# A change to a kernel

A Trainium2 kernel in raw Bass. Each change is traced through the code before it is run; then its result is given, and at the end why.

## The inputs

From the reference program:

~~~python
D_MODEL = 1024
BATCH = 1
SEQ = 256
DEPTH = 4
GRID_W = 64
CTX_LEN = 256
N_MIXERS = 3
N_A = (DEPTH + 2) // 3
N_B = (DEPTH + 1) // 3
N_C = DEPTH // 3
D_FF = 2816
FFN_CONV = 3
A_HEADS = 16
A_KV_HEADS = 4
A_HEAD_DIM = 64
A_WINDOW = 128
A_BLOCK = 128
ROPE_BASE = 10000.0
B_HEADS = 8
B_HEAD_DIM = 128
B_CONV = 3
B_CHUNK = 64
C_HEADS = 4
C_KEY_DIM = 128
C_VAL_DIM = 256
C_GATE_RANK = 16
C_GATE_TAU = 16.0
C_CHUNK = 64
NORM_EPS = 1e-5
DN_ALPHA = (2 * DEPTH) ** 0.25
DN_BETA = (8 * DEPTH) ** -0.25
kernel_name = 'hybrid_interleaved_swa_gdn_gla_prefix_dit'
~~~

The reference program's inputs, by name, type and shape:

~~~text
x: float32 [1, 256, 1024]
c: float32 [1, 1024]
ctx: float32 [1, 256, 1024]
c_ctx: float32 [1024]
ada_w: float32 [4, 1024, 6144]
ada_b: float32 [4, 6144]
ln_g: float32 [4, 2, 1024]
ln_b: float32 [4, 2, 1024]
ffn_w_up: float32 [4, 1024, 5632]
ffn_conv_w: float32 [4, 3, 2816]
ffn_conv_b: float32 [4, 2816]
ffn_w_down: float32 [4, 2816, 1024]
attn_w_qkv: float32 [2, 1024, 1536]
attn_sink: float32 [2, 16]
attn_w_o: float32 [2, 1024, 1024]
gdn_w_in: float32 [1, 1024, 4128]
gdn_conv_w: float32 [1, 3, 3072]
gdn_a_log: float32 [1, 2, 8]
gdn_dt_bias: float32 [1, 2, 8]
gdn_norm_w: float32 [1, 128]
gdn_w_o: float32 [1, 1024, 1024]
gla_w_in: float32 [1, 1024, 3104]
gla_w_gate2: float32 [1, 2, 16, 512]
gla_gate_b: float32 [1, 2, 512]
gla_norm_w: float32 [1, 256]
gla_w_o: float32 [1, 1024, 1024]
~~~

## The kernel

This version passes the check below. Parts that the changes do not touch are left out, as marked.

~~~python
from contextlib import ExitStack, contextmanager
import numpy as np
import concourse.bass as bass
from concourse import mybir
ALU = mybir.AluOpType
ACT = mybir.ActivationFunctionType
AX = mybir.AxisListType
F32 = mybir.dt.float32
F32R = mybir.dt.float32r
U8 = mybir.dt.uint8
P = 128
D = 1024
KT = D // P
CTX = 256
SEQ = 256
TOK = CTX + SEQ
TT = TOK // P
# ... lines 18 to 33 left out
A_HEADS, A_KV, A_HD = 16, 4, 64
A_Q = A_HEADS * A_HD
A_SCALE = A_HD ** -0.5
GRID_W = 64
B_HEADS, B_HD = 8, 128
B_TAIL = 4 * B_HEADS
C_HEADS, C_KD, C_VD, C_RANK, C_TAU = 4, 128, 256, 16, 16.0
C_TAIL = 2 * C_RANK
C_K = C_HEADS * C_KD
# ... lines 43 to 47 left out
CONVW = lambda l, tap: 3 * P + (l * 3 + tap) * FT
CONVB = lambda l: 3 * P + DEPTH * 3 * FT + l * FT
CVEC = 3 * P + DEPTH * 4 * FT
GDNCW = lambda tap: 6 * P + tap * 24
# ... lines 52 to 59 left out
K_ID, K_ONE, K_MEAN, K_TRI, K_TRIB, K_STR, K_STRB, K_ROT, K_AM = [P * i for i in range(9)]
# ... lines 61 to 105 left out
        self.eng, self.own, self.gate = eng, own, gate
        self.at, self.turn = {}, None
    def skip(self, sem, n=1):
        k = sem.name
        self.at[k] = self.at.get(k, 0) + n
    def next(self, sem, n=1):
        self.skip(sem, n)
        v = self.at[sem.name]
        return v if self.turn is None else v + self.turn[0] * self.turn[1][sem.name]
    def step(self):
        self.skip(self.own)
        return 1
    def count(self):
        return self.next(self.own, 0)
# ... lines 120 to 125 left out
        before = dict(self.at)
# ... lines 127 to 134 left out
def build(nc, a, out):
    with ExitStack() as ctx:
        top = [nc.sbuf_base + (-nc.sbuf_base) % 64]
        def sb(name, shape, dt=F32, at=None):
            size = int(np.prod(shape[1:])) * (1 if dt == U8 else 4)
            if at is None:
                at = top[0]
                top[0] += (size + 63) // 64 * 64
            assert at + size <= nc.sbuf_usable_end, (name, at + size)
            return nc.alloc_sbuf_tensor_at(name, shape, dt, offset=at)
        sem = lambda n: ctx.enter_context(nc.semaphore(n))
        banks = ctx.enter_context(nc.psum_tensor("bank", [P, 8, 512], F32))
        bank = [banks[:, i, :] for i in range(8)]
# ... lines 148 to 160 left out
        u_hi = sb("u_hi", [P, KT, TOK], F32R)
        u_lo = sb("u_lo", [P, KT, TOK], F32R)
# ... lines 163 to 173 left out
        gdp = sb("gdp", [P, 2, 2 * B_HEADS])
# ... lines 175 to 180 left out
        AR0 = top[0]
        K4 = 2048
        xin = sb("xin", [P, TT, D], at=AR0)
        rows = sb("rows", [P, ROWT, P], at=AR0 + TT * D * 4)
        msk_f = sb("msk_f", [P, 2 * NL + 1, P], at=AR0 + (TT * D + ROWT * P) * 4)
        ada_0 = sb("ada_0", [P, ADA_SLOTS, UNIT], at=AR0 + 14 * K4)
        xout = sb("xout", [P, 2, D], at=AR0)
        g = sb("g", [P, FT, TOK], at=AR0)
        gs_hi = sb("gs_hi", [P, 4, TOK], F32R, at=AR0 + FT * K4)
        gs_lo = sb("gs_lo", [P, 4, TOK], F32R, at=AR0 + (FT + 4) * K4)
        cv = sb("cv", [P, 2, TOK], at=AR0 + (FT + 8) * K4)
        sT_kept = sb("sT_kept", [P, KT, 30], at=AR0 + (FT + 10) * K4)
        aq = sb("aq", [P, KT, TOK], at=AR0)
# ... lines 194 to 203 stand in the diff
        bo = sb("bo", [P, B_HEADS, TOK], at=AR0 + 24 * K4)
        bg = sb("bg", [P, B_HEADS, TOK], at=ADA0)
        bS = sb("bS", [P, 2, B_HEADS, P], at=LN0)
        bc = sb("bc", [P, 2, TOK], at=LN0)
        bsq = sb("bsq", [P, 2, TOK], at=LN0 + 2 * K4)
        H2 = 2 * B_HEADS
# ... lines 210 to 214 left out
        bt = [[sb(f"b{n}{d}", [P, 4, P], at=U0 + (3 + 6 * d + i) * K4) for i, n in enumerate(("D", "E", "AT", "NL", "TT", "A"))]
              for d in range(2)]
        bT = sb("bT", [P, 4, P], at=U0 + 15 * K4)
        Z0, E0 = AR0, AR0 + 32 * K4
# ... lines 219 to 228 left out
        C_STAGES = C_HEADS * (NL + 2)
        SCAN = {}
        for first, d, hp in ((20, 0, 0), (C_STAGES + 2, 0, 1), (C_STAGES + 20, 1, 0)):
            for st in range(TT):
                SCAN[first + 4 * st] = (d, hp, st)
        state_bank = lambda d, hp, st: (6, 4)[st % 2] if (d, hp) == (1, 1) else 6
        PROJ = [4, 5, 6, 7, 8, 9, 10, 11, 12, 13, 14, 15, 0, 1, 2, 3]
        cq = sb("cq", [P, C_HEADS, TOK], at=AR0)
        ck = sb("ck", [P, C_HEADS, TOK], at=AR0 + 4 * K4)
        cvt = sb("cvt", [P, TT, C_HEADS * C_VD], at=AR0 + 8 * K4)
        cla = sb("cla", [P, TT, 2 * C_K], at=AR0 + 16 * K4)
        cAT = sb("cAT", [P, C_HEADS, TOK], at=AR0 + 24 * K4)
        ckl = sb("ckl", [P, C_HEADS, TT, P], at=AR0 + 28 * K4)
        cqe = sb("cqe", [P, C_HEADS, TOK], at=U0)
# ... lines 243 to 246 left out
        cS = sb("cS", [P, C_HEADS, C_VD], at=LN0)
# ... lines 248 to 253 left out
        cel = sb("cel", [P, C_HEADS, TT], at=LN0 + 6 * K4 + 1536)
# ... lines 255 to 378 left out
        own = {e: sem(f"{e}_step") for e in ("sp", "act", "pe", "dve", "pool")}
        gates = {e: sem(f"{e}_turn") for e in ("sp", "act", "pe", "dve", "pool")}
        q_copied = sem("projection_copied")
        rot_ready = sem("rotated_ready")
        rope_done = sem("rope_done")
        kd_ready = sem("k_ready")
        v_ready = sem("v_ready")
# ... lines 386 to 391 stand in the diff
        pv_done = sem("pv_done")
        oh_ready = sem("o_hi_ready")
        o_ready = sem("o_ready")
        KIND = ["attn", "gdn", "gla", "attn"]
        mixer_units = {"attn": 10, "gdn": 20, "gla": 16}
        unit_of_up = sum(mixer_units[k] for k in KIND) + (LAYERS - 1) * (FT + FT // 2)
        last = lambda l: l == DEPTH - 1
        toks = lambda l: slice(CTX if last(l) else 0, TOK)
        seqs = lambda l: (1,) if last(l) else (0, 1)
        half = lambda s: slice(s * CTX, s * CTX + 256)
        quad = lambda t: t.rearrange("p (a b) -> p a b", a=4)
        ident = con[:, K_ID:K_ID + P]
# ... lines 404 to 410 left out
        def _(eng):
# ... lines 412 to 424 left out
            def load_ada(n):
                if n >= ADA_FIRST + 2:
                    eng.wait_ge(ada_done, sp.next(ada_done))
                src = ada_half(0, n % 2, slice(n // 2 * ADA_N, (n // 2 + 1) * ADA_N))
# ... lines 429 to 432 left out
            for n, w in enumerate((a["gdn_a_log"], a["gdn_dt_bias"])):
                eng.dma_start(gdp[:, n, :], w.rearrange("o d h -> o (d h)").to_broadcast([P, 2 * B_HEADS])).then_inc(s_con, 16)
# ... lines 435 to 456 left out
            for l in range(LAYERS):
# ... lines 458 to 498 left out
                S = last(l)
# ... lines 500 to 520 left out
        def _(eng):
            pool = Engine(eng, own["pool"], gates["pool"])
            unit = [0]
            def split(n=1, pieces=4, ahead=None):
                for _ in range(n):
                    s = unit[0] % 2
                    eng.wait_ge(w_loaded[s], pool.next(w_loaded[s], 16))
                    pool.stand()
                    for q in range(pieces):
                        if ahead:
                            ahead(q)
                        if unit[0] > 0:
                            eng.wait_ge(w_done, pool.next(w_done))
                            pool.stand()
                        src = w_raw[:, s, q * PIECE:(q + 1) * PIECE]
                        eng.tensor_scalar(w_hi[:, q, :], src, 1.0, 0.0, ALU.mult, ALU.add).then_inc(pool.own, pool.step())
                        eng.wait_ge(pool.own, pool.count())
                        pool.stand()
                        eng.tensor_tensor(w_lo[:, q, :], src, w_hi[:, q, :].bitcast(F32), ALU.subtract).then_inc(w_split, 1)
                    pool.skip(w_done, 4 - pieces)
                    unit[0] += 1
            def new_x(l, w, tiles=range(KT)):
                for t in tiles:
                    eng.wait_ge(uhi_ready, pool.next(uhi_ready))
                    T = toks(l)
# ... lines 546 to 573 left out
            def linear_attention():
# ... lines 575 to 578 left out
                for d in range(2):
                    for n in range(C_HEADS * (NL + 2)):
# ... lines 581 to 594 left out
                            part = lambda t: t.rearrange("p (n z b) -> p n z b", z=2, b=b)[:, :, 1 - d, :]
                            ins = eng.tensor_tensor(part(cqf[:, N % 3, :]), part(cq[:, h, :]), part(F), ALU.mult)
                        ins.then_inc(qf_ready, 1)
                        if v >= 2:
                            part = lambda t: t.rearrange("p (n z b) -> p n z b", z=2, b=b)[:, :, d, :]
# ... lines 600 to 605 stand in the diff
                if KIND[l] == "attn":
                    if last(l):
                        split(2, 2)
# ... lines 609 to 614 stand in the diff
                if KIND[l] == "gla":
# ... lines 616 to 626 stand in the diff
                    new_x(l, 0)
                else:
                    split(1, ahead=lambda q: new_x(l, 0, between[q]))
                    split(1)
                pieces = 2 if last(l) else 4
                with pool.loop((FT + FT // 2 - 1) // 2 - (0 if last(l) else 1), {w_loaded[0]: 16, w_loaded[1]: 16, w_done: 8, own["pool"]: 2 * pieces}):
                    split(2, pieces)
                if l + 1 < LAYERS:
                    split(1)
                    if last(l + 1):
                        split(1, 2, ahead=lambda q: new_x(l, 1, tiles_of[q]))
                    else:
                        split(1, ahead=lambda q: new_x(l, 1, between[q]))
        @block.scalar
        def _(eng):
            act = Engine(eng, own["act"], gates["act"])
            def make_u(l_aff, w, l, ada_layer=None):
                S = toks(l)
                for t in range(KT):
# ... lines 646 to 654 left out
                    for s in seqs(l):
                        eng.activation(u32[:, t % 2, half(s)], x[:, t, half(s)], ACT.Identity,
                                                bias=aff[:, l_aff, 2 * w + 1, t, s:s + 1],
                                                scale=aff[:, l_aff, 2 * w, t, s:s + 1]).then_inc(act.own, act.step())
                    eng.wait_ge(act.own, act.count())
                    eng.activation(u_hi[:, t, S], u32[:, t % 2, S], ACT.Copy).then_inc(uhi_ready, 1)
# ... lines 661 to 664 left out
            def upper(s, first=3):
                for q, n in ((2, first), (3, 1)):
# ... lines 667 to 671 left out
                    eng.activation(w_hi[:, q, :], w_raw[:, s, q * PIECE:(q + 1) * PIECE], ACT.Copy).then_inc(w_round, 1)
            def attention(l):
                slot, T = l // 3, toks(l)
                qts = range(T.start // P, TT)
# ... lines 676 to 679 left out
                for n in range(5):
# ... lines 681 to 684 left out
                    for m in range(2):
                        b = bank[(n % 2) * 2 + m]
                        dst, S = (aq[:, 2 * n + m, T], T) if n < 4 else (ak[:, m, :], slice(0, TOK))
                        eng.activation(dst, b[:, S], ACT.Copy).then_inc(q_copied, 1)
                act.skip(w_done, 4)
                eng.wait_ge(rope_done, act.next(rope_done, 10))
                for gi in range(A_KV):
                    for r in (0, 64):
                        ins = eng.activation(akd[r:r + 64, gi, :], ak[64 * (gi % 2):64 * (gi % 2) + 64, gi // 2, :], ACT.Copy)
                        if (gi, r) == (A_KV - 1, 64):
                            ins.then_inc(kd_ready, 1)
# ... lines 696 to 704 stand in the diff
                        for m in range(2):
                            eng.wait_ge(pt_ready, act.next(pt_ready))
                            eng.activation(apt[:, j % 3, m, 0:NK], bank[4 + m][:, 0:NK], ACT.Copy).then_inc(pts_ready, 1)
                    if i < len(pairs):
                        NK = keys(pairs[i][1]) * P
                        es = ast[:, 2, i % 4, :]
# ... lines 711 to 725 stand in the diff
            def delta_net():
                tail_hi()
                for p in range(17):
                    if p < 16:
                        eng.wait_ge(w_done, act.next(w_done, 4))
                    if p < 16 and not 8 <= p < 12:
                        if p in (5, 6, 7, 12):
                            eng.wait_ge(hv_ready, act.next(hv_ready, 2))
                        for m in range(2):
                            j = 2 * PROJ[p] + m
                            eng.activation(bc[:, m, :], bank[(p % 2) * 2 + m][:], ACT.Identity,
                                           scale=vec[:, GDNCW(1) + j:GDNCW(1) + j + 1]).then_inc(conv_c, 1)
# ... lines 738 to 758 left out
                    if p == 1:
                        eng.wait_ge(sm_a, act.next(sm_a))
                        eng.activation(b_e[:], b_ax[:], ACT.Exp, scale=-1.0).then_inc(act.own, act.step())
                        eng.activation(gdp[:, 0, :], gdp[:, 0, :], ACT.Exp).then_inc(act.own, act.step())
# ... lines 763 to 765 left out
                    if p == 4:
                        eng.wait_ge(sm_a, act.next(sm_a, 2))
                        eng.activation(b_negc[:], b_ngc[:], ACT.Exp, scale=-1.0).then_inc(act.own, act.step())
                        eng.activation(b_kd[:], b_kd[:], ACT.Exp).then_inc(act.own, act.step())
                        eng.activation(b_egl[:], bank[6][:, 64:128].rearrange("p (t h) -> p t h", t=TT), ACT.Exp).then_inc(sm_b, 1)
                    if p == 5:
                        for d in range(2):
                            eng.wait_ge(zd_ready, act.next(zd_ready))
                            eng.activation(zN[d][:, 0:1024], zN[d][:, 0:1024], ACT.Exp).then_inc(ze_ready, 1)
                    if p == 6:
                        eng.wait_ge(kk32_ready, act.next(kk32_ready))
                        for m in range(2):
                            eng.activation(kkc[:, :, 16 * m:16 * m + 16].rearrange("p c t -> p t c"),
                                           bank[4 + m][:].rearrange("p (t c) -> p t c", c=32), ACT.Copy).then_inc(kkc_ready, 1)
                eng.wait_ge(sm_a, 6)
                eng.wait_ge(st_zero, act.next(st_zero))
                for s in range(TT):
                    for hg in range(2):
                        first = (s, hg) == (0, 0)
# ... lines 785 to 798 left out
                        for d in range(2):
# ... lines 800 to 805 left out
                            eng.activation(Dm[:], Dm[:], ACT.Exp).then_inc(dt_ready, 1)
                            eng.activation(E[:].rearrange("p a b -> p (a b)"), bank[3 * d][:], ACT.Exp).then_inc(e_ready, 1)
                        for d in range(2):
                            Am = bt[d][5]
                            eng.wait_ge(a_ready, act.next(a_ready))
                            for q in range(2):
                                S, T = slice(64 * q + 32 * d, 64 * q + 32 * d + 32), slice(64 * q + 32 - 32 * d, 64 * q + 64 - 32 * d)
                                ins = eng.activation(Am[T, :, S], quad(bank[3 * d][T, :])[:, :, S], ACT.Copy)
                            ins.then_inc(am_ready, 1)
                        for d in range(2):
                            Am = bt[d][5]
                            S, T = slice(64 * d, 64 * d + 64), slice(64 - 64 * d, 128 - 64 * d)
                            eng.wait_ge(a_ready, act.next(a_ready))
                            eng.activation(Am[T, :, S], quad(bank[3 * d][T, :])[:, :, S], ACT.Copy).then_inc(am_ready, 1)
                eng.wait_ge(ty_ready, act.next(ty_ready, 2))
                eng.wait_ge(bo_ready, 16)
            def linear_attention():
                eng.wait_ge(tail_loaded, act.next(tail_loaded, 16))
                eng.activation(tw_hi[:], ctw[:], ACT.Copy).then_inc(tail_h, 1)
                for n in range(8):
# ... lines 826 to 835 left out
                    if n in (2, 3):
# ... lines 837 to 842 left out
                        for i in range(4):
                            eng.activation(clg[:, i, :], clg[:, i, :], ACT.Exp, scale=-1.0).then_inc(act.own, act.step())
# ... lines 845 to 851 left out
                eng.activation(warm[:], con[:, K_COL:K_COL + 1], ACT.Exp).then_inc(act.own, act.step())
                eng.wait_ge(act.own, act.count())
                for d in range(2):
                    for n in range(C_HEADS * (NL + 2)):
# ... lines 856 to 860 left out
                        if v == 0:
                            if (d, h) > (0, 0):
                                eng.wait_ge(qf_ready, N - 2)
                                eng.wait_ge(kf_ready, (d * C_HEADS + h) * NL - 2)
                            eng.wait_ge(cum_ready, act.next(cum_ready))
                            eng.activation(cb[:, h % 2, :], B, ACT.Copy).then_inc(cb_ready, 1)
                            eng.activation(F, B, ACT.Exp, scale=1.0 / C_TAU).then_inc(f_ready, 1)
# ... lines 868 to 870 left out
                            eng.activation(cel[:, h, :], end, ACT.Exp, scale=1.0 / C_TAU).then_inc(el_ready, 1)
                        elif v == 1:
                            eng.activation(F, F, ACT.Exp, scale=1.0 / C_TAU).then_inc(f_ready, 1)
                        else:
                            part = lambda z: F.rearrange("p (n z b) -> p n z b", z=2, b=LEVELS[NL + 1 - v])[:, :, z, :]
                            eng.activation(part(1 - d), part(1 - d), ACT.Exp, scale=1.0 / C_TAU)
                            eng.activation(part(d), part(d), ACT.Exp, scale=-1.0 / C_TAU).then_inc(f_ready, 1)
                        step = SCAN.get(d * C_STAGES + n - 4)
                        if step and step[0] == 0:
                            _, hp, st = step
                            tk = slice(st * P, (st + 1) * P)
                            eng.wait_ge(od_ready, act.next(od_ready))
                            eng.activation(co[:, 4 * hp:4 * hp + 4, tk], quad(bank[4 + hp][:]), ACT.Copy).then_inc(bo_ready, 1)
# ... lines 884 to 886 left out
            def head_finish(o, heads, dim):
# ... lines 888 to 895 left out
                eng.activation(srow[:], bank[5][:, 0:P], ACT.Sqrt, bias=con[:, K_COL + 2:K_COL + 3],
                               scale=1.0 / dim).then_inc(rt_ready, 1)
                for t in tiles:
                    eng.wait_ge(og2_ready, act.next(og2_ready))
                    eng.activation(u_hi[:, t, :], o[:, t, :], ACT.Copy).then_inc(oh_ready, 1)
# ... lines 901 to 905 left out
            def norm_stats(l, w, ada_layer=None):
                S = toks(l)
# ... lines 908 to 911 left out
                eng.activation(crow[strips, :], bank[STAT[w][0]][strips, 0:P], ACT.Copy, scale=KT / CENTRE[w]).then_inc(cc_ready, 1)
                r0 = act.next(r_ready, 0)
                for i, t in enumerate(SQUARES[w]):
# ... lines 915 to 920 left out
                    eng.activation(sq[:, i % 4, S], x[:, t, S], ACT.Square).then_inc(sq_ready, 1)
# ... lines 922 to 934 left out
            for l in range(LAYERS):
                T = toks(l)
# ... lines 937 to 966 left out
                def up_pair(i, load):
# ... lines 968 to 974 left out
                    for m in range(2):
                        f = i * 2 + m
                        eng.activation(cv[:, m, T], bank[m][:, T], ACT.Identity,
                                       bias=vec[:, bass.ds(f + CONVB(l), 1)],
                                       scale=vec[:, bass.ds(f + CONVW(l, 1), 1)]).then_inc(conv_c, 1)
# ... lines 980 to 1005 left out
                def g_hi(slot, gf, wait):
# ... lines 1007 to 1011 left out
                    eng.activation(gs_hi[:, slot, T], gf, ACT.Copy).then_inc(gs_h, 1)
# ... lines 1013 to 1030 left out
        def _(eng):
# ... lines 1032 to 1051 left out
            def tile_unit(hi, lo, banks, T, between, shared):
                for m in range(2):
                    for k in range(KT):
# ... lines 1055 to 1059 left out
                        for n, (w, v) in enumerate(((w_hi, lo), (w_lo, hi), (w_hi, hi))):
# ... lines 1061 to 1067 left out
            def token_unit(banks):
                for q in range(4):
                    eng.wait_ge(w_split, pe.next(w_split))
                    for k in (2 * q, 2 * q + 1):
                        for t in range(TT):
                            c = (k % 2) * 256
                            for n, (w, v) in enumerate(((w_hi, u_lo), (w_lo, u_hi), (w_hi, u_hi))):
# ... lines 1075 to 1077 left out
            def attention(l):
                slot, T = l // 3, toks(l)
                qts = range(T.start // P, TT)
                def rotate(t, src):
                    if t >= 2:
                        eng.wait_ge(rot_used, pe.next(rot_used))
                    eng.matmul(bank[4 + t % 2][:, 0:SEQ], con[:, K_ROT:K_ROT + P], src, start=True, stop=True).then_inc(rot_ready, 1)
                for n in range(5):
                    column_unit(u_hi, u_lo, (0, 1) if n % 2 == 0 else (2, 3), T if n < 4 else slice(0, TOK),
                                first=(first_tile if l == 0 else u_tile) if n == 0 else None, shared=last(l) and 1 <= n <= 3)
# ... lines 1088 to 1097 left out
                pairs = [(t, qt) for t in range(KT) for qt in qts]
                keys = lambda qt: TT if qt >= 2 else 2
                for i in range(len(pairs) + 4):
                    if i < len(pairs):
                        t, qt = pairs[i]
                        NK = keys(qt) * P
                        if i >= 2:
                            eng.wait_ge(exp_done, pe.next(exp_done))
                        for c in range(0, NK, 256):
                            for m in range(2):
                                r = 64 * m
                                mm = eng.matmul(bank[2 * (i % 2) + m][:, c:c + 256], aq[r:r + 64, t, qt * P:(qt + 1) * P],
                                                akd[r:r + 64, t // 2, c:c + 256], start=True, stop=(qt < 2 or c == 0))
                        if qt >= 2:
                            c = 384 if qt == 2 else 256
                            for m in range(2):
# ... lines 1114 to 1139 stand in the diff
                    if l == 0 and i >= 2 and i % 4 in (2, 3) and (i - 2) // 4 < ADA_BLOCKS - ADA_FIRST // 2:
                        if i == 2:
                            eng.wait_ge(mod_ready, pe.next(mod_ready))
                        elif i % 4 == 2:
                            eng.wait_ge(ada_added, pe.next(ada_added))
                        ada_unit(i % 2, ada_w, i % 2, ada_loaded[i % 2])
                    if l == 0 and i >= 5 and i % 4 == 1:
# ... lines 1147 to 1153 stand in the diff
                i = 0
                for n, tiles in enumerate(heads):
                    for _ in tiles:
                        eng.wait_ge(hs_ready, pe.next(hs_ready))
                        strips(0, bank[5], con[:, K_HOT + 31 - n:K_HOT + 63 - n], sq[:, i % 4, :], i == 0, i == KT - 1).then_inc(hs_used, 1)
                        i += 1
                eng.wait_ge(hs_used, pe.next(hs_used, KT))
                eng.sem_inc(ss_ready, 1)
                eng.wait_ge(hr_ready, pe.next(hr_ready))
                for n in range(4):
# ... lines 1164 to 1169 stand in the diff
                    if 4 + k < heads:
                        factor_rows(4 + k)
                return first
            def linear_attention():
                for n in range(8):
                    if n >= 2:
                        eng.wait_ge(q_copied, pe.next(q_copied, 2))
                    column_unit(u_hi, u_lo, (0, 1) if n % 2 == 0 else (2, 3), slice(0, TOK), first=u_tile if n == 0 else None)
# ... lines 1178 to 1204 left out
                def scan_out(d, hp, st):
                    tl = st if d == 0 else st ^ 1
                    tk = slice(tl * P, (tl + 1) * P)
# ... lines 1208 to 1282 left out
            def delta_net():
# ... lines 1284 to 1328 left out
                for s in range(TT):
                    for hg in range(2):
                        first = (s, hg) == (0, 0)
# ... lines 1332 to 1508 left out
            for t in range(ROWT):
                R = ROWS[t]
                eng.transpose(bank[t][:, 0:R], rows[0:R, t, :], ident[0:R, 0:R]).then_inc(rows_t, 1)
            eng.wait_ge(s_in, pe.next(s_in, 32))
            for t in range(KT):
                if t < ROWT:
                    eng.wait_ge(vec_ready, pe.next(vec_ready))
                for j in range(TT):
                    mm = eng.transpose(bank[t][:, j * P:(j + 1) * P], xin[:, j, t * P:(t + 1) * P], ident)
# ... lines 1518 to 1524 left out
            for l in range(LAYERS):
                T = toks(l)
                seen.clear()
                if KIND[l] == "attn":
                    attention(l)
                if KIND[l] == "gdn":
                    delta_net()
                    head_finish([(h,) for h in range(B_HEADS)])
                if KIND[l] == "gla":
                    linear_attention()
                    head_finish([(2 * h, 2 * h + 1) for h in range(C_HEADS)])
                for n in range(3):
                    if n == 2:
# ... lines 1538 to 1544 stand in the diff
                more = l + 1 < LAYERS
                if l == 0:
                    eng.wait_ge(mod_ready, pe.next(mod_ready))
                def last_tiles(m, inside):
                    if m == 0 and inside:
# ... lines 1550 to 1562 left out
                tile_unit(u_hi, u_lo, (2, 3), T, last_tiles, last(l))
                square_sum(l, 0, 7)
                mean_rows(l, 0)
                if more:
                    if l > 0:
                        eng.wait_ge(sT_ready, pe.next(sT_ready))
                    ada_block_unit(0, first=True)
# ... lines 1570 to 1579 left out
                def up_pair(i, first=None):
                    column_unit(u_hi, u_lo, (0, 1), T, first=first, shared=last(l) and first is None)
# ... lines 1582 to 1589 left out
                    column_unit(u_hi, u_lo, (2, 3), T, shared=last(l))
# ... lines 1591 to 1668 left out
        def _(eng):
# ... lines 1670 to 1673 left out
            def modulation(l, parts=range(6), add=True, by_block=False):
# ... lines 1675 to 1684 left out
                for w in range(2):
                    scale, shift = (aff[:, l, 2 * w + k] for k in (0, 1))
# ... lines 1687 to 1690 left out
                    eng.tensor_scalar(scale, part(3 * w + 1), 1.0, None, ALU.add).then_inc(dve.own, dve.step())
# ... lines 1692 to 1698 left out
                    eng.tensor_tensor(shift, scale, bias, ALU.mult).then_inc(dve.own, dve.step())
                    eng.wait_ge(dve.own, dve.count())
                    eng.tensor_tensor(shift, shift, part(3 * w), ALU.add).then_inc(dve.own, dve.step())
                    eng.tensor_tensor(scale, scale, gain, ALU.mult).then_inc(dve.own, dve.step())
# ... lines 1703 to 1713 left out
            def u_low(l, t):
                S = toks(l)
                eng.wait_ge(uhi_ready, dve.next(uhi_ready))
                eng.tensor_tensor(u_lo[:, t, S], u32[:, t % 2, S], u_hi[:, t, S].bitcast(F32), ALU.subtract).then_inc(u_ready, 1)
# ... lines 1718 to 1731 left out
            def ada_rows():
                eng.wait_ge(ada_done, dve.next(ada_done, 2))
                eng.tensor_copy(arow[:], bank[7][:]).then_inc(ada_copied, 1)
                last_ = slice(2 * ADA_BLOCKS - 2, 2 * ADA_BLOCKS)
# ... lines 1736 to 1738 left out
            def ada_copy(first=False):
                eng.wait_ge(ada_done, dve.next(ada_done, 2))
                dve.stand()
                if not first:
# ... lines 1743 to 1745 left out
            def upper(s):
                for q in (2, 3):
                    eng.wait_ge(w_round, dve.next(w_round))
                    dve.stand()
                    eng.tensor_tensor(w_lo[:, q, :], w_raw[:, s, q * PIECE:(q + 1) * PIECE], w_hi[:, q, :].bitcast(F32),
                                      ALU.subtract).then_inc(w_fourth, 1)
                dve.skip(w_done, 4)
            def attention(l):
                slot, T = l // 3, toks(l)
                qts = range(T.start // P, TT)
                cos, sin = con[:, K_COS:K_COS + SEQ], con[:, K_SIN:K_SIN + SEQ]
                Q = unit_of_up - 10
                for t in range(10):
# ... lines 1759 to 1764 left out
                    eng.tensor_tensor(art[:, t % 2, :], bank[4 + t % 2][:, 0:SEQ], sin, ALU.mult).then_inc(rot_used, 1)
# ... lines 1766 to 1768 left out
                    eng.tensor_tensor(v, v, art[:, t % 2, :], ALU.add).then_inc(rope_done, 1)
                eng.wait_ge(w_done, dve.next(w_done, 24))
                for t in range(TT):
                    eng.tensor_copy(av[:, t, :], bank[t][:, 0:256]).then_inc(v_ready, 1)
# ... lines 1773 to 1785 stand in the diff
                        eng.wait_ge(score_ready, dve.next(score_ready))
                        eng.tensor_reduce(mx, banks[:, 2 * (i % 2):2 * (i % 2) + 2, 0:keys(qt) * P], AX.X, ALU.max).then_inc(dve.own, dve.step())
                        eng.wait_ge(dve.own, dve.count())
                        eng.scalar_tensor_tensor(nm, mx, -A_SCALE, nsink[:, slot, 2 * t:2 * t + 2], ALU.mult, ALU.min).then_inc(dve.own, dve.step())
                        eng.wait_ge(dve.own, dve.count())
                        eng.tensor_tensor(es, sink[:, slot, 2 * t:2 * t + 2], nm, ALU.add).then_inc(nm_ready, 1)
# ... lines 1792 to 1807 stand in the diff
                        n = ADA_FIRST // 2 + (i - 5) // 4
                        eng.wait_ge(ada_turned, dve.next(ada_turned))
                        dve.skip(ada_turned, -1)
                        mod_add(l, n * 4, n * 4 + 4, bank[7][:, 0:8]).then_inc(ada_added, 1)
# ... lines 1812 to 1814 left out
            def tail_low():
                eng.wait_ge(tail_h, dve.next(tail_h))
                eng.tensor_tensor(tw_lo[:], tw[:], tw_hi[:].bitcast(F32), ALU.subtract).then_inc(tail_ready, 1)
            def conv(cb, b, w0, w2, S):
                v3 = lambda t, lo, hi: t.rearrange("p (s n) -> p s n", s=2)[:, S[0]:S[-1] + 1, lo:hi]
# ... lines 1820 to 1825 left out
            def z_row(d, i):
                J = slice(0, i) if d == 0 else slice(i + 1, 16)
# ... lines 1828 to 1833 left out
            def z_sum(d, i):
                J = slice(0, i) if d == 0 else slice(i + 1, 16)
# ... lines 1836 to 1840 left out
            def z_product(out, left, right, i):
                tmp = ztmp[:].rearrange("p a b -> p (a b)").rearrange("p (i k j) -> p i k j", i=4, k=16)
                eng.wait_ge(dve.own, dve.count())
                eng.tensor_tensor(tmp, right.unsqueeze(1).to_broadcast([P, 4, 16, 16]),
                                  left[:, i:i + 4, :].unsqueeze(2).to_broadcast([P, 4, 16, 16]), ALU.mult).then_inc(dve.own, dve.step())
                eng.wait_ge(dve.own, dve.count())
                eng.tensor_reduce(out[:, :, i:i + 4].rearrange("p k i -> p i k"), tmp, AX.X, ALU.add).then_inc(dve.own, dve.step())
            def z_level(d, stage):
                N, U = (t[d][:, 0:1024].rearrange("p (i j) -> p i j", j=32) for t in (zN, zT))
                a, b = (slice(0, 16), slice(16, 32)) if d == 0 else (slice(16, 32), slice(0, 16))
# ... lines 1851 to 1858 left out
            def z_decays():
# ... lines 1860 to 1866 left out
                for d in range(2):
                    N = zN[d][:, 0:1024]
                    v = N.rearrange("p (i j) -> p i j", j=32)
                    eng.tensor_tensor(v, zg[:, d].unsqueeze(1).to_broadcast([P, 32, 32]), zg[:, d].unsqueeze(2).to_broadcast([P, 32, 32]),
                                      ALU.subtract).then_inc(dve.own, dve.step())
# ... lines 1872 to 1927 left out
            def root_inverted():
                eng.wait_ge(rt_ready, dve.next(rt_ready))
                eng.reciprocal(srow[:], srow[:]).then_inc(hf_ready, 1)
# ... lines 1931 to 2066 left out
            def linear_attention():
# ... lines 2068 to 2070 left out
                eng.tensor_tensor(tw_lo[:], ctw[:], tw_hi[:].bitcast(F32), ALU.subtract).then_inc(tail_ready, 1)
                eng.wait_ge(tail_done, dve.next(tail_done))
                eng.tensor_copy(clow[0:C_TAIL, :], bank[7][0:C_TAIL, :]).then_inc(low_ready, 1)
                for i in range(8):
                    t, z = divmod(i, 2)
                    eng.wait_ge(l1_ready, dve.next(l1_ready))
                    eng.scalar_tensor_tensor(cla[:, t, z * C_K:(z + 1) * C_K], bank[4 + i % 4][:], 0.0, clg[:, i % 4, :],
                                             ALU.min, ALU.subtract).then_inc(la_ready, 1)
# ... lines 2079 to 2107 left out
                for N in range(2 * C_STAGES + 3):
                    if N < 2 * C_STAGES:
# ... lines 2110 to 2117 left out
                        if v == 1:
# ... lines 2119 to 2122 left out
                            eng.tensor_tensor(q(F), q(R)[:, :, c:c + 1].to_broadcast([P, TT, P]), q(B), ALU.subtract).then_inc(dx_ready, 1)
                        elif v >= 2:
# ... lines 2125 to 2127 left out
                            eng.tensor_tensor(pair(F), pair(B), pair(R)[:, :, r:r + 1].to_broadcast([P, TOK // (2 * b), 2 * b]),
                                              ALU.subtract).then_inc(dx_ready, 1)
# ... lines 2130 to 2155 left out
            def head_finish(o, gate, heads, nw):
# ... lines 2157 to 2166 left out
                eng.reciprocal(srow[:], srow[:]).then_inc(hr_ready, 1)
                for i in range(len(heads) + 1):
# ... lines 2169 to 2175 left out
                    if i >= 1:
                        for t in heads[i - 1]:
                            eng.wait_ge(oh_ready, dve.next(oh_ready))
                            eng.tensor_tensor(u_lo[:, t, :], o[:, t, :], u_hi[:, t, :].bitcast(F32), ALU.subtract).then_inc(o_ready, 1)
            def centred(l, w, t, ahead=False):
                S = toks(l)
# ... lines 2182 to 2191 left out
            def norm(l, w, final=False, behind=None):
                S = toks(l)
# ... lines 2194 to 2201 left out
                def move(t):
                    eng.tensor_tensor(x[:, t, S], x[:, t, S], mean, ALU.subtract).then_inc(dve.own, dve.step())
                    moved.append(dve.count())
                def variance():
                    eng.wait_ge(dve.own, squared)
                    eng.wait_ge(var_ready, dve.next(var_ready))
                    eng.tensor_tensor(srow[strips, :], bank[STAT[w][1]][strips, 0:P], d2row[strips, :], ALU.subtract).then_inc(vr_ready, 1)
                def inverse():
                    eng.wait_ge(std_ready, dve.next(std_ready))
                    eng.reciprocal(srow[strips, :], srow[strips, :]).then_inc(dev_ready, 1)
# ... lines 2212 to 2259 left out
            for l in range(LAYERS):
                T = toks(l)
# ... lines 2262 to 2306 left out
                def up_pair(i, behind=None, final=False):
                    if not more:
                        upper((U + 1) % 2)
                    for m in range(2):
# ... lines 2311 to 2314 left out
                        S = seqs(l)
# ... lines 2316 to 2337 left out
                def g_lo(slot, gf):
                    eng.wait_ge(gs_h, dve.next(gs_h))
                    dve.stand()
                    eng.tensor_tensor(gs_lo[:, slot, T], gf, gs_hi[:, slot, T].bitcast(F32), ALU.subtract).then_inc(gs_ready, 1)
# ... lines 2342 to 2383 left out
            S = slice(CTX, TOK)
# ... lines 2385 to 2410 left out
~~~

## The check

Each version is built for the chip and then run in the instruction-level simulator with its race detector on. The run must end, and the outputs must be finite and agree with the reference within bounds. A version can fail by a data race, a semaphore race, a deadlock, NaN or inf, wrong values, a read of memory that it has not written, or a refusal by the build. The simulator fills memory that was never written with NaN and refuses most reads of bytes that still belong to an earlier tile. The race detector takes semaphore waits and drains, with what follows from them, as order. Queue order serves between TensorE's matmuls and transposes, except in the row-tile case below; on another engine it does not order a compute instruction's write after an earlier compute instruction's read, whatever the distance. It also counts as data races, when nothing orders them, two engines on one PSUM bank and 32-partition quadrant, reads included; two matmuls from different row tiles of one tiling mode into one bank and quadrant; and two Pool instructions in which different Q7 cores both read or both write the same 16 partitions, the cores being counted from each operand's start partition. A wait on an engine's compute instruction covers its earlier compute instructions. Most reads of SBUF or PSUM bytes last written under another tensor's name are refused, padding included.

## Change 1, to the kernel above

~~~diff
--- before.py
+++ after.py
@@ -194,10 +194,10 @@
         ak = sb("ak", [P, 2, TOK], at=AR0 + 8 * K4)
         akd = sb("akd", [P, A_KV, TOK], at=AR0 + 10 * K4)
         av = sb("av", [P, TT, 256], at=AR0 + 14 * K4)
-        ap_ = sb("ap", [P, 3, 2, TOK], at=AR0 + 16 * K4)
-        apt = sb("apt", [P, 3, 2, TOK], at=AR0 + 22 * K4)
-        art = sb("art", [P, 2, SEQ], at=AR0 + 28 * K4)
-        ast = sb("ast", [P, 5, 4, 2], at=AR0 + 29 * K4)
+        ap_ = sb("ap", [P, 4, 2, TOK], at=AR0 + 16 * K4)
+        apt = sb("apt", [P, 3, 2, TOK], at=AR0 + 24 * K4)
+        art = sb("art", [P, 2, SEQ], at=AR0 + 30 * K4)
+        ast = sb("ast", [P, 5, 4, 2], at=AR0 + 31 * K4)
         bq = sb("bq", [P, B_HEADS, TOK], at=AR0)
         bk = sb("bk", [P, B_HEADS, TOK], at=AR0 + 8 * K4)
         bv = sb("bv", [P, TT, B_HEADS, P], at=AR0 + 16 * K4)
@@ -386,6 +386,7 @@
         score_ready = sem("scores_ready")
         nm_ready = sem("maximum_ready")
         exp_done = sem("exp_done")
+        sums_inverted = sem("sums_inverted")
         p_ready = sem("p_ready")
         pt_ready = sem("pt_ready")
         pts_ready = sem("pt_copied")
@@ -600,6 +601,15 @@
                             eng.tensor_tensor(part(ckf[:, N % 3, :]), part(ck[:, h, :]), part(F), ALU.mult).then_inc(kf_ready, 1)
                 eng.wait_ge(lv_ready, pool.next(lv_ready, 3))
                 eng.wait_ge(od_ready, pool.next(od_ready, 2 * TT))
+            def normalised(l):
+                qts = range(toks(l).start // P, TT)
+                pairs = [(t, qt) for t in range(KT) for qt in qts]
+                for j, (_, qt) in enumerate(pairs):
+                    NK = (TT if qt >= 2 else 2) * P
+                    eng.wait_ge(sums_inverted, pool.next(sums_inverted))
+                    for m in range(2):
+                        pj = ap_[:, j % 4, m, 0:NK]
+                        eng.tensor_scalar(pj, pj, ast[:, 4, j % 4, m:m + 1], None, ALU.mult).then_inc(p_ready, 1)
             split(1)
             pool.skip(uhi_ready, KT)
             for l in range(LAYERS):
@@ -609,6 +619,8 @@
                         split(2)
                     else:
                         split(5)
+                    split(1)
+                    normalised(l)
                 if KIND[l] == "gdn":
                     split(14)
                     delta_net()
@@ -616,11 +628,10 @@
                     split(10)
                     linear_attention()
                 if last(l):
-                    split(1)
                     split(3, 2)
                     split(1)
                 else:
-                    split(5)
+                    split(4 if KIND[l] == "attn" else 5)
                 between = ((0, 1, 2), (3, 4), (5, 6), (7,))
                 tiles_of = ((0, 1, 2, 3), (4, 5, 6, 7))
                 if last(l):
@@ -696,9 +707,9 @@
                 pairs = [(t, qt) for t in range(KT) for qt in qts]
                 keys = lambda qt: TT if qt >= 2 else 2
                 pv0 = act.next(pv_done, 0)
-                for i in range(len(pairs) + 4):
-                    if 0 <= i - 2 < len(pairs):
-                        j = i - 2
+                for i in range(len(pairs) + 3):
+                    if 0 <= i - 3 < len(pairs):
+                        j = i - 3
                         NK = keys(pairs[j][1]) * P
                         if j >= 3:
                             eng.wait_ge(pv_done, pv0 + (j - 3) // 2 + 1)
@@ -711,15 +722,11 @@
                         eng.wait_ge(nm_ready, act.next(nm_ready))
                         eng.activation(es, es, ACT.Exp).then_inc(act.own, act.step())
                         for m in range(2):
-                            ins = eng.activation(ap_[:, i % 3, m, 0:NK], bank[2 * (i % 2) + m][:, 0:NK], ACT.Exp, scale=A_SCALE,
+                            ins = eng.activation(ap_[:, i % 4, m, 0:NK], bank[2 * (i % 2) + m][:, 0:NK], ACT.Exp, scale=A_SCALE,
                                                  bias=ast[:, 1, i % 4, m:m + 1], accum_out=ast[:, 3, i % 4, m:m + 1])
                         ins.then_inc(exp_done, 1)
-                    if i >= 5 and i % 2 == 1:
-                        e = (i - 5) // 2
-                        t, q = pairs[2 * e]
-                        eng.wait_ge(pv_done, pv0 + e + 1)
-                        eng.activation(u_hi[:, t, q * P:(q + 2) * P], bank[6][:, 0:256], ACT.Copy).then_inc(oh_ready, 1)
                 act.skip(pv_done, len(pairs) // 2)
+                act.skip(oh_ready, len(pairs) // 2)
             def tail_hi():
                 eng.wait_ge(tail_loaded, act.next(tail_loaded, 16))
                 eng.activation(tw_hi[:], tw[:], ACT.Copy).then_inc(tail_h, 1)
@@ -1114,26 +1121,26 @@
                                 mm = eng.matmul(bank[2 * (i % 2) + m][:, c:c + P], ident, con[:, K_AM + (qt - 2) * P:K_AM + (qt - 1) * P],
                                                 start=False, stop=True)
                         mm.then_inc(score_ready, 1)
-                    if i - 2 >= len(pairs) and i - 3 < len(pairs):
+                    if i - 3 == len(pairs):
                         eng.wait_ge(pts_ready, pe.next(pts_ready, 2))
-                    if 0 <= i - 2 < len(pairs):
-                        j = i - 2
-                        eng.wait_ge(p_ready, pe.next(p_ready))
+                    if 0 <= i - 3 < len(pairs):
+                        j = i - 3
                         for m in range(2):
-                            if i >= 3:
+                            eng.wait_ge(p_ready, pe.next(p_ready))
+                            if j >= 1:
                                 eng.wait_ge(pts_ready, pe.next(pts_ready))
                             for kt in range(keys(pairs[j][1])):
-                                mm = eng.transpose(bank[4 + m][:, kt * P:(kt + 1) * P], ap_[:, j % 3, m, kt * P:(kt + 1) * P], ident)
+                                mm = eng.transpose(bank[4 + m][:, kt * P:(kt + 1) * P], ap_[:, j % 4, m, kt * P:(kt + 1) * P], ident)
                             mm.then_inc(pt_ready, 1)
-                    if i % 2 == 0 and 0 <= i - 4 < len(pairs):
-                        if i >= 6:
+                    if i % 2 == 1 and 0 <= i - 5 < len(pairs):
+                        if i >= 9:
                             eng.wait_ge(o_ready, pe.next(o_ready))
-                        for j in (i - 4, i - 3):
+                        for j in (i - 5, i - 4):
                             t, qt = pairs[j]
                             n = keys(qt)
                             for kt in range(n):
                                 for m in range(2):
-                                    mm = eng.matmul(bank[6][64 * m:64 * m + 64, j % 2 * P:(j % 2 + 1) * P],
+                                    mm = eng.matmul(bank[6][64 * m:64 * m + 64, j % 4 * P:(j % 4 + 1) * P],
                                                     av[:, kt, t // 2 * 64:t // 2 * 64 + 64], apt[:, j % 3, m, kt * P:(kt + 1) * P],
                                                     start=(kt == 0), stop=(kt == n - 1))
                         mm.then_inc(pv_done, 1)
@@ -1147,7 +1154,6 @@
                         ada_turn(0, 7)
                 if l == 0:
                     eng.wait_ge(ada_added, pe.next(ada_added))
-                eng.wait_ge(o_ready, pe.next(o_ready))
                 pe.skip(rot_used, 2)
                 pe.skip(exp_done, 2)
             def head_finish(heads):
@@ -1164,6 +1170,9 @@
                     factor_rows(n)
             def factor_rows(n):
                 rows_of(0, bank[4 + n % 4], n).then_inc(rb_ready, 1)
+            def pair_tile(k):
+                if k >= KT - 2:
+                    eng.wait_ge(o_ready, pe.next(o_ready))
             def o_tile(heads):
                 def first(k):
                     eng.wait_ge(o_ready, pe.next(o_ready))
@@ -1538,7 +1547,7 @@
                         mean_sum(l, 0, 0)
                         mean_sum(l, 0, 1)
                     column_unit(u_hi, u_lo, (0, 1) if n % 2 == 0 else (2, 3), T,
-                                first=o_tile(B_HEADS if KIND[l] == "gdn" else C_HEADS) if n == 0 and KIND[l] != "attn" else None,
+                                first=None if n > 0 else pair_tile if KIND[l] == "attn" else o_tile(B_HEADS if KIND[l] == "gdn" else C_HEADS),
                                 shared=last(l) and n >= 1)
                 for t in range(2, 4):
                     mean_sum(l, 0, t)
@@ -1773,13 +1782,6 @@
                 pairs = [(t, qt) for t in range(KT) for qt in qts]
                 keys = lambda qt: TT if qt >= 2 else 2
                 for i in range(len(pairs) + 5):
-                    if i >= 6 and i % 2 == 0:
-                        e = (i - 6) // 2
-                        t, q = pairs[2 * e]
-                        S = slice(q * P, (q + 2) * P)
-                        eng.wait_ge(oh_ready, dve.next(oh_ready))
-                        eng.tensor_tensor(u_lo[:, t, S], bank[6][:, 0:256], u_hi[:, t, S].bitcast(F32),
-                                          ALU.subtract).then_inc(o_ready, 1)
                     if i < len(pairs):
                         t, qt = pairs[i]
                         mx, nm, es = (ast[:, k, i % 4, :] for k in (0, 1, 2))
@@ -1792,16 +1794,18 @@
                     if 0 <= i - 1 < len(pairs):
                         j = i - 1
                         es, total, rec = (ast[:, k, j % 4, :] for k in (2, 3, 4))
-                        NK = keys(pairs[j][1]) * P
                         eng.wait_ge(exp_done, dve.next(exp_done))
                         eng.tensor_tensor(rec, es, total, ALU.add).then_inc(dve.own, dve.step())
                         eng.wait_ge(dve.own, dve.count())
-                        eng.reciprocal(rec, rec).then_inc(dve.own, dve.step())
-                        eng.wait_ge(dve.own, dve.count())
-                        for m in range(2):
-                            pj = ap_[:, j % 3, m, 0:NK]
-                            ins = eng.tensor_scalar(pj, pj, ast[:, 4, j % 4, m:m + 1], None, ALU.mult)
-                        ins.then_inc(p_ready, 1)
+                        eng.reciprocal(rec, rec).then_inc(sums_inverted, 1)
+                    if i >= 6 and i % 2 == 0:
+                        e = (i - 6) // 2
+                        t, q = pairs[2 * e]
+                        S, O = slice(q * P, (q + 2) * P), bank[6][:, e % 2 * 256:(e % 2 + 1) * 256]
+                        eng.wait_ge(pv_done, dve.next(pv_done))
+                        eng.tensor_copy(u_hi[:, t, S], O).then_inc(oh_ready, 1)
+                        eng.wait_ge(oh_ready, dve.next(oh_ready))
+                        eng.tensor_tensor(u_lo[:, t, S], O, u_hi[:, t, S].bitcast(F32), ALU.subtract).then_inc(o_ready, 1)
                     if l == 0 and 4 <= i <= len(pairs) and i % 4 == 0:
                         ada_copy(i == 4)
                     if l == 0 and i >= 5 and i % 4 == 1:
~~~

### Trace

1. The hunks in order:
   - `ap_` grows from 3 to 4 slots; `apt`, `art` and `ast` move up by 2*K4.
   - A new semaphore `sums_inverted` appears.
   - Pool gains `normalised(l)`: in-place `tensor_scalar` on `ap_`, scaled by `ast[:, 4]`, incrementing `p_ready` twice per pair.
   - Pool's splits in the attention layers are regrouped around that call.
   - ACT's transpose copies lag by 3 instead of 2, its `ap_` index is modulo 4, its copy of bank 6 into `u_hi` is removed, and it skips `oh_ready`.
   - PE's transposes lag by 3, with `p_ready` waited per m; P·V moves to odd i, its `o_ready` wait starts at i>=9, and its output columns become `j % 4 * P` of bank 6.
   - PE loses its last `o_ready` wait; `pair_tile` carries two such waits into the output projection.
   - DVE drops the scaling, increments `sums_inverted`, and copies and subtracts bank 6 by halves after waiting on `pv_done`.

2. Space. K4 = 2048 bytes. `ap_` is 4*2*512*4 = 16384 bytes = 8*K4, so it covers 16..24. `apt` is 6*K4, covering 24..30. `art` is 2*256*4 = 2048 bytes, covering 30..31. `ast` is 160 bytes from 31*K4. `bo` already spans 24..32, and `cv` lies at 30..32, so all of this stays within bytes the region uses. Each tensor is written under its own name before it is read: `ap_` by ACT's Exp, `ast` 3 by `accum_out`, `ast` 4 by DVE. This closes.

3. Pool's work. Are its inputs ready? DVE waits `exp_done` for pair j, which sits on the m=1 activation and covers m=0, then adds, waits, and runs `eng.reciprocal(rec, rec).then_inc(sums_inverted, 1)`. Pool waits one count per pair. Operands are SBUF fp32 starting at partition 0, so each Q7 core stays on its own 16 partitions. PE waits `p_ready` before each m: counts 1 and 2 for j=0, 3 and 4 for j=1. Pool issues m in that order, so the counts match.

4. Reuse of `ap_` and `rec`. Could ACT overwrite slot 0 at i=4 while pair 0 is being read? At i=3 ACT handled j=0 by waiting `pt_ready` twice, and those transposes followed Pool's scaling, so slot 0 is free before i=4. For `rec`, DVE writes slot 0 again for j=4 at its trip 5, after `exp_done` for pair 4. ACT issues that Exp after `pt_ready` of pair 1, which stands behind Pool's reads of pairs 0 and 1 and behind `sums_inverted`. Both the read and the earlier DVE write are ordered through that chain.

5. Split order on Pool. One unit before the layers, then 5, then 1, makes unit 6 the first output-projection unit, written before `normalised`. Its `w_done` waits concern unit 5, the v unit, which PE finishes before the pair loop. Then 4 more follow: 5+1+4 = 10, the same total as 5+5. In the last layer the split(1) merely moves earlier. No circular wait is visible.

6. Counts of `o_ready`. Layer 0 has 32 pairs and 16 P·V groups, e=0..15, at PE trips i=5,7,...,35; the loop ends at 35. Waits at i=9..35 make 14, and `pair_tile` at k=6 and 7 adds 2, total 16. DVE trips 6,8,...,36 produce 16. After 14 waits e=0..13 are done, which is tiles 0..6; k=7 has received all 16. In layer 3, 16 pairs give 8 groups: 6 waits plus 2 match. The hidden body of `column_unit` decides when `first(k)` is called; `o_tile` is used in the same way.

7. `oh_ready`: DVE now increments and waits for it itself, one at a time, between the copy to `u_hi` and the subtraction. ACT's skip adds 16 to its own tally, matching DVE's increments. `apt` reuse is still held by ACT's `pv_done` wait `pv0 + (j - 3) // 2 + 1`: j=3 waits for group 0, which read j=0 and 1.

8. Bank 6. `banks` is [P, 8, 512] F32, so `bank[6]` is 2048 bytes per partition, exactly one PSUM bank. Group e writes columns 0..255 when e is even (j%4 = 0, 1) and 256..511 when odd (j%4 = 2, 3). The halves are disjoint in columns but lie in one bank, over the same partitions: m=0 covers 0..63, m=1 covers 64..127. DVE reads all 128 partitions of a half. The Trainium skill's PSUM page says that two different engines collide on a bank and quadrant even at disjoint columns. So, can PE write group 1 while DVE reads group 0?

9. PE at i=7 issues group 1 (j=2, 3). Its condition `if i >= 9` means no `o_ready` wait there. Its other waits by that point include:
   - `exp_done` at i=7 is count 6, pair 5, requiring DVE's `nm_ready` of trip 5.
   - `p_ready` for j=4 requires `sums_inverted` for pair 4, which DVE gives at trip 5.
   - `pts_ready` for j=3 is ACT's copy at its trip 6, held by `pv_done` of group 0 and standing behind ACT's Exps up to pair 5.
   - In layer 0, `ada_added` at i=6 comes from DVE's trip 5.

   DVE reads group 0 at trip 6: `eng.tensor_copy(u_hi[:, t, S], O)`, then the subtraction, both after the nm of trip 6 and the reciprocal for pair 5. Nothing PE has waited for includes those reads.

10. A middle trip. At i=9, group 2, PE waits `o_ready` count 1, which is group 0. It overwrites columns 0..255 safely as bytes, yet DVE's reading of group 1 in columns 256..511 at trip 8 remains unordered. At i=11 the wait covers group 1 while DVE reads group 2. At i=35 (group 15) the count is 14, and group 14's read is still unordered. Before the change one group occupied the bank, with `o_ready` of group e-1 waited for before group e.

11. The reverse order, PE finishing group e+1 before DVE reads group e, is not forced either: DVE's gate is `pv_done` of group e. Finiteness and final sums are not at issue first, since the columns differ.

12. Forecast. The Pool handoff, slot reuse, counters and split order all close. The two halves of bank 6 leave a TensorE write and VectorE reads on the same bank and quadrants with no order between them, from group 1 in layer 0 on. This is an absence of any ordering chain rather than a matter of timing, so the detector should report a data race as a PSUM bank conflict.

Verdict before the run: it fails with a data race (chance of passing: 5 in 100).

### Result

The version failed with a data race.

~~~text
PsumBankConflict: PSUM bank conflict (core 0): DVE READ(bank) and the earlier PE WRITE(bank) both use PSUM bank 6, partitions 0-31, and nothing orders them: the earlier instruction is PE instruction #518 and engine DVE is only synchronized with PE instructions through #495.
Prior Instruction I-5950 :  PE Matmult out=[dt.float32@bank_set+3328:[[4096, 64], [1, 128]]] in=[dt.float32@apt_92_set+2048:[[3072, 128], [1, 128]], dt.float32@av_90_set:[[1024, 128], [1, 64]]] start_tensor_calc=True stop_tensor_calc=False tile_size=(128, 64) tile_position=(0, 0) 
Current Instruction I-16792 : DVE TensorCopy wait:S[pv_done]>=1 out=[dt.float32r@u_hi_61_set:[[4096, 128], [1, 256]]] in=[dt.float32@bank_set+3072:[[4096, 128], [1, 256]]]  update:S[o_hi_ready]++1
~~~

## Trying a fix

Steps 8 to 10 found it: PE #518 is group 1's matmul at columns 256 on (`bank_set+3328`, j=3), DVE's `tensor_copy` reads group 0 at `+3072`. Both use bank 6, unordered, since `if i >= 9` omits the i=7 wait and leaves later waits one group behind.

~~~diff
--- before.py
+++ after.py
@@ -1134,5 +1134,5 @@
                             mm.then_inc(pt_ready, 1)
                     if i % 2 == 1 and 0 <= i - 5 < len(pairs):
-                        if i >= 9:
+                        if i >= 7:
                             eng.wait_ge(o_ready, pe.next(o_ready))
                         for j in (i - 5, i - 4):
@@ -1172,5 +1172,5 @@
                 rows_of(0, bank[4 + n % 4], n).then_inc(rb_ready, 1)
             def pair_tile(k):
-                if k >= KT - 2:
+                if k == KT - 1:
                     eng.wait_ge(o_ready, pe.next(o_ready))
             def o_tile(heads):
~~~

Group e now waits for group e-1's subtraction, so DVE leaves bank 6 first. Waits total 15+1=16 in layer 0 and 7+1=8 in layer 3; tiles 0 to 6 are covered before the projection. The wait at PE trip i needs only DVE trip i-1, whose inputs come from PE trip i-1 or earlier, so no cycle appears. The remaining risk is a hidden fault in left-out lines, such as `column_unit` or reused space. Chance of passing: 85 in 100.

The patched version passed the check.

The wait from i=7 on closes the fault, since it orders DVE's reads of the previous group before PE's next writes. The change to `pair_tile` only keeps the number of waits equal to the number of increments. The pass shows that the counts fit the left-out `column_unit`. The chip was not tried. The patch cures by order and gives up PE's writing of one group while DVE reads the previous one; the column halves stay but no longer buy that overlap. The first cause says "j=3": `bank_set+3328` is 3072 + 256, the columns of j=2, and `j % 4 * P` gives 384 for j=3.

## Why change 1 failed

The deciding rule is on the Trainium skill's PSUM page, and the checker applies it: two engines collide by bank and 32-partition quadrant, even at disjoint columns. Before the change PE waited for `o_ready` of the previous group from i=6 on, and that count followed both ACT's copy and DVE's subtraction.

A chip could be harmed (not run): the page reports `PSUM_COLLISION`, status 1004 and wrong data for colliding reads if the accesses overlap in time.

The trace in hindsight. The forecast was right, and for the right cause. Steps 8 and 9 decided it.

Step 11's remark on final sums holds for bytes only; the PSUM page reports wrong data for colliding reads even at disjoint columns.

Step 6 rested on the left-out body of `column_unit`. The patched version keeps the four `ap_` slots, the Pool handoff and the split order, changes only the two `o_ready` conditions, and passes. That supports steps 2 to 5 and 7.

To carry over. When a change double-buffers matmul output by splitting one PSUM bank into column halves and relaxes the wait between writer and reader, check order per bank and quadrant, since disjoint columns do not separate two engines.
